# A change to a kernel

A Trainium2 kernel in Tile for eight cores. Each change is traced through the code before it is run; then its result is given, and at the end why.

## The inputs

From the reference program:

~~~python
D_MODEL = 1024
BATCH = 1
SEQ = 1024
DEPTH = 1
N_Q_HEADS = 8
N_KV_HEADS = 2
HEAD_DIM = 64
Q_GROUP = N_Q_HEADS // N_KV_HEADS
ATT_WIDTH = N_Q_HEADS * HEAD_DIM
KV_WIDTH = N_KV_HEADS * HEAD_DIM
WINDOW = 128
ATT_BLOCK = 128
SGU_WIDTH = D_MODEL // 2
SGU_GROUPS = 8
SGU_GROUP_DIM = SGU_WIDTH // SGU_GROUPS
SGU_CHUNK = 128
N_BRANCHES = 2
IN_WIDTH = ATT_WIDTH + 2 * KV_WIDTH + 2 * SGU_WIDTH + N_BRANCHES * D_MODEL
D_FF = 256 * ((8 * D_MODEL // 3 + 255) // 256)
CONV_WIDTH = 3
NORM_EPS = 1e-6
NEG_INF = -1e30
kernel_name = "hybrid_gated_swa_sgu_convffn"
_drawn_inputs = setup_float32
def setup_float32(seed: int = 0) -> dict:
    key = jax.random.key(0)
    ks = jax.random.split(key, 20)
    f32 = jnp.float32
    def nrm(k, shape, scale):
        return jax.random.normal(k, shape, f32) * scale
    return {
        "x": nrm(ks[0], (BATCH, SEQ, D_MODEL), 1.0),
        "mix_norm": 1.0 + nrm(ks[1], (DEPTH, D_MODEL), 0.05),
        "w_in": nrm(ks[2], (DEPTH, D_MODEL, IN_WIDTH), D_MODEL ** -0.5),
        "q_norm": 1.0 + nrm(ks[3], (DEPTH, HEAD_DIM), 0.05),
        "k_norm": 1.0 + nrm(ks[4], (DEPTH, HEAD_DIM), 0.05),
        "sinks": nrm(ks[5], (DEPTH, N_Q_HEADS), 0.5),
        "sgu_norm": 1.0 + nrm(ks[6], (DEPTH, SGU_WIDTH), 0.05),
        "w_s": nrm(ks[7], (DEPTH, SGU_GROUPS, SGU_CHUNK, SGU_CHUNK), SGU_CHUNK ** -0.5),
        "b_s": 1.0 + nrm(ks[8], (DEPTH, SGU_GROUPS, SGU_CHUNK), 0.1),
        "w_oa": nrm(ks[9], (DEPTH, ATT_WIDTH, D_MODEL), ATT_WIDTH ** -0.5),
        "w_ob": nrm(ks[10], (DEPTH, SGU_WIDTH, D_MODEL), SGU_WIDTH ** -0.5),
        "w_out": nrm(ks[11], (DEPTH, D_MODEL, D_MODEL), D_MODEL ** -0.5),
        "ffn_norm": 1.0 + nrm(ks[12], (DEPTH, D_MODEL), 0.05),
        "w_up": nrm(ks[13], (DEPTH, D_MODEL, 2 * D_FF), D_MODEL ** -0.5),
        "conv_w": nrm(ks[14], (DEPTH, CONV_WIDTH, 2 * D_FF), CONV_WIDTH ** -0.5),
        "conv_b": nrm(ks[15], (DEPTH, 2 * D_FF), 0.02),
        "w_down": nrm(ks[16], (DEPTH, D_FF, D_MODEL), D_FF ** -0.5),
    }
def setup_float32(seed=0):
    import zlib
    import numpy as np
    out = dict(_drawn_inputs(seed))
    spreads = {}
    factors = {'q_norm': 7.881, 'k_norm': 8.0, 'sinks': 200.0, 'sgu_norm': 4.398, 'conv_b': 4.12}
    for name, (base, spread) in spreads.items():
        noise = np.random.default_rng([zlib.crc32(name.encode()), seed]).standard_normal(out[name].shape)
        drawn = base * np.exp(spread * noise) if base else spread * noise
        out[name] = __import__('jax').numpy.asarray(drawn.astype(out[name].dtype))
    for name, factor in factors.items():
        out[name] = (out[name] * factor).astype(out[name].dtype)
    return out
def setup_inputs():
    return {k: jnp.asarray(v).astype(jnp.bfloat16) for k, v in setup_float32(0).items()}
~~~

## The kernel

This version passes the check below. Lines that stand in the diff are not repeated here, as marked.

~~~python
import numpy as np
import ml_dtypes
from concourse import bass, mybir
from concourse.kernels.custom_comms.operand import get_peer_info
from concourse.libnrt import ArmIdentity
G = [list(range(8))]
ARMS = [ArmIdentity(k, n=128) for k in range(128)]
PA = {a.logical: a.pa for a in ARMS}
BF = mybir.dt.bfloat16
F32 = mybir.dt.float32
A = mybir.AluOpType
AF = mybir.ActivationFunctionType
# ... lines 13 to 18 stand in the diff
    shape[dim] = n
    return ap.broadcast_to(shape)
def input_shard_spec():
    return {}
def _consts():
    bf = ml_dtypes.bfloat16
    i = np.arange(128)
    m_own = (i[:, None] <= i[None, :]).astype(np.float32)
    big = np.concatenate([np.eye(128), m_own, 1.0 - m_own], 1)
    slopes = 2.0 ** -(np.arange(8) + 1.0)
    feat = np.zeros((8, 128, 22))
    for c in range(8):
        for b in range(2):
            for h in range(4):
                s = slopes[c % 2 * 4 + h]
                feat[c, :, (b * 4 + h) * 2] = -s * (b * 128 + i)
                feat[c, :, (b * 4 + h) * 2 + 1] = s
        for b in range(3):
            feat[c, :, 16 + b * 2] = 1.0
            feat[c, :, 17 + b * 2] = -1e30 if c < 2 and b == 0 else i + (b - 1) * 128.0
    mask = (i[None, :] <= i[:, None]).astype(np.int32)
    ind = np.zeros((4, 2, 128))
    for g in range(4):
        ind[g, g // 2, (g % 2) * 64:(g % 2) * 64 + 64] = 1.0
    return big.astype(bf), feat.reshape(1024, 22).astype(bf), mask, ind.reshape(4, 256).astype(bf)
def kernel(tc, ins, outs):
    nc = tc.nc
    out = outs[0]
    big_h, feat_h, mask_h, ind_h = _consts()
    big_d = nc.inline_tensor(big_h, name="c_big")
    feat_d = nc.inline_tensor(feat_h, name="c_feat")
    mask_d = nc.inline_tensor(mask_h, name="c_mask")
    ind_d = nc.inline_tensor(ind_h, name="c_ind")
    x = ins["x"][0]
    w_in = ins["w_in"][0].rearrange("(a p) f -> p a f", p=128)
    w_oa = ins["w_oa"][0].rearrange("(a p) f -> p a f", p=128)
    w_ob = ins["w_ob"][0].rearrange("(a p) f -> p a f", p=128)
# ... lines 56 to 67 stand in the diff
    SYNC = mybir.DependencyInfo(mybir.DependencyClass.Sync, mybir.DependencyReason.SCHED_ONLY)
    with tc.sbuf_pool(name="sb", bufs=1) as sb, tc.sbuf_pool(name="wp", bufs=22) as wp, \
            tc.psum_pool(name="ps", bufs=8) as ps:
# ... lines 71 to 80 stand in the diff
        def ld_cols(src, off, dyn=None):
            t = wtile([128, 8, 256])
            sl = bass.ds(dyn + off, 256) if dyn is not None else slice(off, off + 256)
            for k in range(2):
# ... lines 85 to 90 stand in the diff
        nc.scalar.dma_start(out=big[:], in_=big_d[:, :])
        ident = big[:, 0:128]
        m_own = big[:, 128:256]
        m_prev = big[:, 256:384]
        prm0 = sb.tile([16, 128], BF, name="prm0")
# ... lines 96 to 103 stand in the diff
        mask = sb.tile([128, 128], mybir.dt.int32, name="mask")
# ... lines 105 to 113 stand in the diff
        nc.sync.dma_start(out=snk[:], in_=bc(ins["sinks"][:, bass.ds(half * 4, 4)], 0, 128))
        ld(xs[0][:], x[bass.ds(prv * 128, 128), :])
        win["sv"] = ld_cols(w_in, 1280, half * 256)
        wsr = sb.tile([128, 4, 128], BF, name="wsr")
        ld(wsr[:], ins["w_s"][0][bass.ds(half * 4, 4)].rearrange("g i j -> i g j"))
        sgg = sb.tile([128, 256], BF, name="sgg")
        nc.sync.dma_start(out=sgg[:], in_=bc(ins["sgu_norm"][:, bass.ds(half * 256, 256)], 0, 128))
# ... lines 121 to 129 stand in the diff
            t = wtile([128, 4, 512])
            for k, hs in enumerate((half, other)):
                ld(t[:, k * 2:k * 2 + 2, :], src[:, bass.ds(hs * 2, 2), bass.ds(half * 512, 512)])
            wab.append(t)
        wo = []
        for n in range(2):
            t = wtile([128, 4, 512])
            for k in range(2):
                ld(t[:, k * 2:k * 2 + 2, :], w_o[:, bass.ds(half * 4 + k * 2, 2), n * 512:(n + 1) * 512])
# ... lines 139 to 159 stand in the diff
        for j in range(6):
            k0, k1 = j * 2, min(j * 2 + 2, NFF)
            t = wtile([128, 2, 1024])
            for k in range(k0, k1):
                ld(t[:, k - k0:k - k0 + 1, :], w_dn[:, bass.ds(half * NFF + k, 1), :])
                wd[k] = t[:, k - k0, :]
        gsr = sb.tile([128, 2], F32, name="gsr")
        yl = sb.tile([128, 2, 2, 256], BF, name="yl")
        yr = sb.tile([128, 2, 2, 256], BF, name="yr")
        xr = sb.tile([128, 2, 512], BF, name="xr")
        hr = sb.tile([128, 8, 128], BF, name="hr")
        hal = sb.tile([128, 2, 16], BF, name="hal")
        dr = sb.tile([128, 2, 512], BF, name="dr")
        evs = [sb.tile([128, 8, b - a], BF, name=f"ev{i}") for i, (a, b) in enumerate(CH)]
# ... lines 174 to 179 stand in the diff
                n *= d
            nc.gpsimd.tensor_scalar(dst, src, eps, None, A.add)
            nc.gpsimd.tensor_tensor(dst, dst, nhalf[:, 0:n], A.pow)
        with tc.collective(replica_groups=G,
                           shared_outs=[gsr[:], yr[:, 0], yr[:, 1], xr[:, 0], xr[:, 1], hr[:], hal[:, 0], hal[:, 1], dr[:, 0], dr[:, 1]]
                           + [e[:] for e in evs],
                           sems=10 + len(CH)) as cc, \
                tc.manual_schedule(engines={E.PE, E.Activation, E.DVE, E.Pool, E.SP}):
            s_gs, s_ya, s_ys, s_x0, s_x1, s_h0, s_ho, s_hp, s_d0, s_d1 = cc.sems[0:10]
            s_o = cc.sems[10:]
            def send(arm, to, dst, src, sem):
                info = get_peer_info(arm.pa, PA[to])
                cc.remote_dma(dst, src, remote_sem=sem, pid=info.peer_pid,
                              routing_id=info.peer_routing_id, dma_engine_mask=info.peer_dma_mask)
            def inc(src, dst):
                return bin(get_peer_info(PA[src], PA[dst]).peer_dma_mask).count("1")
            def pair_send(dst, src, sem):
                for arm in tc.SwitchCoreId(n=128, engines=[E.Pool]):
                    send(arm, arm.logical ^ 1, dst, src, sem)
            hx = sb.tile([128, 8, 3, 128], BF, name="hx")
            pv = sb.tile([128, 104], F32, name="pv")
            xns = {}
            def stats(b):
                xt = xs[b]
                sq = sb.tile([128, 1024], BF, name="scr", tag="scr", bufs=2)
# ... lines 205 to 217 stand in the diff
                for hh in range(2):
                    pt = bank(BF, 512)
                    for a in range(4):
                        c = hh * 4 + a
                        nc.tensor.transpose(pt[:, a * 128:(a + 1) * 128], xn[:, c * 128:(c + 1) * 128], ident)
                    if hh == 0:
                        nc.vector.tensor_tensor(hx[:, 0:4, b, :], pt[:].rearrange("p (a t) -> p a t", a=4),
                                                bc(pv[:, 0:4].unsqueeze(2), 2, 128), A.mult)
# ... lines 226 to 231 stand in the diff
            stats(1)
            stats(2)
            normed(1)
# ... lines 235 to 271 stand in the diff
            kss = sb.tile([128, 3], F32, name="kss")
# ... lines 273 to 282 stand in the diff
                    nc.tensor.matmul(SV[:, b * 256:(b + 1) * 256], hx[:, k, 1 + b, :], win["sv"][:, k, :], start=k == 0, stop=k == 7)
            qT = sb.tile([66, 8, 128], BF, name="qT")
            for g in range(2):
                qTp = bank(BF, 512)
                for hh in range(4):
                    nc.tensor.transpose(qTp[0:66, hh * 128:(hh + 1) * 128], qa[:, g * 4 + hh, :], ident)
                nc.scalar.activation(qT[:, g * 4:g * 4 + 4, :].rearrange("p h t -> p (h t)"), qTp[0:66, :], AF.Identity, scale=qsc[:])
            kTp = bank(BF, 384)
            for j in range(3):
                nc.tensor.transpose(kTp[0:66, j * 128:(j + 1) * 128], ka[:, j, :], ident)
            kT = sb.tile([66, 3, 128], BF, name="kT")
            nc.scalar.copy(kT[:].rearrange("p j t -> p (j t)"), kTp[0:66, :])
            wT = sb.tile([128, 4, 128], BF, name="wT")
            wTp = bank(BF, 512)
            for g in range(4):
                nc.tensor.transpose(wTp[:, g * 128:(g + 1) * 128], wsr[:, g, :], ident)
            nc.vector.tensor_tensor(wT[:], wTp[:].rearrange("p (g i) -> p g i", g=4), bc(m_own.unsqueeze(1), 1, 4), A.mult)
            tg = [sb.tile([128, 4, 256], F32, name=f"tg{s}") for s in range(2)]
            gps = {}
            def gates(s, c):
                gp = bank()
                for t in range(2):
                    for k in range(8):
                        nc.tensor.matmul(gp[:, t * 256:(t + 1) * 256], win["g", s, c][:, k, t * 128:(t + 1) * 128], hx[:, k, 1:3, :],
                                         start=k == 0, stop=k == 7)
                gps[s, c] = gp
            def gtanh(s, c):
                nc.scalar.activation(tg[s][:, c * 2:c * 2 + 2, :].rearrange("p c t -> p (c t)"), gps[s, c][:], AF.Tanh, scale=0.5)
            negm = sb.tile([128, 8], F32, name="negm")
            den = sb.tile([128, 8], F32, name="den")
            es = sb.tile([128, 8], F32, name="es")
            rec = sb.tile([128, 8], F32, name="rec")
            P = sb.tile([128, 8, 128], BF, name="P")
            sps = []
            for b in range(2):
                sp = bank()
                so = bank()
                sps.append((sp, so))
# ... lines 321 to 326 stand in the diff
                sp3 = sp[:].rearrange("p (h t) -> p h t", h=4)
# ... lines 328 to 340 stand in the diff
            gates(0, 0)
            gv = sb.tile([128, 2, 256], F32, name="gv")
            gss = sb.tile([128, 2], F32, name="gss")
            gsq = sb.tile([128, 2, 256], F32, name="scr", tag="scr", bufs=2)
            nc.scalar.activation(gv[:].rearrange("p b c -> p (b c)"), SV[:], AF.Gelu_apprx_tanh)
# ... lines 346 to 359 stand in the diff
            PT3 = PTp[:].rearrange("p (h t) -> p h t", h=8)
            for h in range(8):
                nc.tensor.transpose(PTp[:, h * 128:(h + 1) * 128], P[:, h, :], ident)
            for b in range(2):
# ... lines 364 to 371 stand in the diff
                    o = yp[par * 64:(par + 1) * 64, b * 256:(b + 1) * 256]
                    for j, pt in enumerate((PTv, PTo)):
                        nc.tensor.matmul(o, vb[:, b + j, :], pt[:, b * 4 + par:b * 4 + 4:2, :],
# ... lines 375 to 382 stand in the diff
            rstd(grs[:], grs[:], 512e-6)
            nc.gpsimd.tensor_scalar(grs[:], grs[:], 512.0 ** 0.5, None, A.mult)
            vn = sb.tile([128, 2, 256], BF, name="vn")
            for b in range(2):
                nc.vector.scalar_tensor_tensor(vn[:, b, :], gv[:, b, :], grs[:, b:b + 1], sgg[:], A.mult, A.mult)
            mp = bank()
            for t in range(2):
                nc.tensor.matmul(mp[:, t * 256:(t + 1) * 256], ind[:, t, :], bsp[:], start=t == 0, stop=False, skip_group_check=True)
            for t in range(2):
                for b in range(2):
                    for par in range(2):
                        g = t * 2 + par
                        nc.tensor.matmul(mp[par * 64:(par + 1) * 64, t * 256 + b * 128:t * 256 + (b + 1) * 128],
# ... lines 396 to 403 stand in the diff
                if not rem:
                    mm[s, c] = bank()
                yy = yr if rem else yl
                for t in range(2):
                    for k in range(2):
# ... lines 409 to 427 stand in the diff
                om = bank()
                for k in range(4):
                    nc.tensor.matmul(om[:], mT4[:, k, bass.ds(pother, 1), :], wo[n][:, k, :], start=k == 0, stop=k == 3)
                nc.scalar.copy(xsn[:, n], om[:])
                pair_send(xr[:, n], xsn[:, n], (s_x0, s_x1)[n])
            x2 = sb.tile([128, 1024], F32, name="x2")
            x2b = sb.tile([128, 1024], BF, name="x2b")
            s2 = sb.tile([128, 2], F32, name="s2")
            sq2 = sb.tile([128, 1024], BF, name="scr", tag="scr", bufs=2)
            ow = []
            for n in range(2):
                om = bank()
# ... lines 440 to 445 stand in the diff
            for n in range(2):
# ... lines 447 to 460 stand in the diff
                tp = bank()
                for t in range(4):
# ... lines 463 to 469 stand in the diff
            for arm in tc.SwitchCoreId(n=128, engines=[E.Pool]):
                L = arm.logical
                r = L % 8
                if r % 2 == 0:
                    send(arm, L + 1, hal[:, 1], hl[:], s_ho)
                    nc.gpsimd.tensor_copy(hal[:, 0], hl[:])
                elif r < 7:
                    send(arm, L + 1, hal[:, 1], hl[:], s_ho)
                    send(arm, L + 2, hal[:, 0], hl[:], s_hp)
                if r > 0:
                    cc.wait_inc(s_ho, inc(L - 1, L), acquire=[hal[:, 1]])
                if r > 1 and r % 2 == 1:
                    cc.wait_inc(s_hp, inc(L - 2, L), acquire=[hal[:, 0]])
# ... lines 483 to 488 stand in the diff
            zs = {}
            EARLY = 3
            def up_own(i):
# ... lines 492 to 498 stand in the diff
                        nc.tensor.matmul(zs[v, i][:, 0:132], wup_of[v, i][:, k, :], H[:, k, 0:132], start=k == 0, stop=k == 7)
            def up(i):
                for v in range(2):
                    zs[v, i] = bank()
                    for k in range(8):
                        nc.tensor.matmul(zs[v, i][:, 0:260], wup_of[v, i][:, k, :], H[:, k, :], start=k == 0, stop=k == 7)
            def conv(i):
                cv = []
                for v in range(2):
                    z = zs[v, i][:, 0:260].rearrange("p (s t) -> p s t", s=2)
                    c = 16 + v * NFF + i
                    t0 = sb.tile([128, 2, 128], F32, name=f"t0{v}", tag=f"t0{v}", bufs=3)
                    nc.scalar.activation(t0[:], z[:, :, 2:130], AF.Identity, bias=pv[:, c + 6 * NFF:c + 6 * NFF + 1],
                                         scale=pv[:, c + 4 * NFF:c + 4 * NFF + 1])
                    nc.vector.scalar_tensor_tensor(t0[:], z[:, :, 1:129], pv[:, c + 2 * NFF:c + 2 * NFF + 1], t0[:], A.mult, A.add)
                    nc.vector.scalar_tensor_tensor(t0[:], z[:, :, 0:128], pv[:, c:c + 1], t0[:], A.mult, A.add)
                    cv.append(t0)
                return cv
# ... lines 517 to 523 stand in the diff
            for i in range(NFF):
                if i < EARLY:
                    up_rest(i)
                else:
                    up(i)
                cv = conv(i)
                if prev is not None:
                    glu(i - 1, prev)
                prev = cv
            glu(NFF - 1, prev)
            dsn = sb.tile([128, 2, 512], BF, name="dsn")
            ob = [bank(), bank()]
            for n in range(2):
                for k in range(NFF - 1):
                    nc.tensor.matmul(ob[n][:], gT[:, 0, k, :], wd[k][:, n * 512:(n + 1) * 512], start=k == 0, stop=False)
            for n in range(2):
                nc.tensor.matmul(ob[n][:], gT[:, 0, NFF - 1, :], wd[NFF - 1][:, n * 512:(n + 1) * 512], start=False, stop=True)
                nc.scalar.copy(dsn[:, n], ob[n][:])
                pair_send(dr[:, n], dsn[:, n], (s_d0, s_d1)[n])
            for n in range(2):
                cc.wait_inc((s_d0, s_d1)[n], 16, acquire=[dr[:, n]])
                nc.vector.tensor_tensor(x2[:, n * 512:(n + 1) * 512], x2[:, n * 512:(n + 1) * 512], dr[:, n], A.add)
            for ci, (a, b) in enumerate(CH):
                o = bank(F32, b - a)
                for k in range(NFF):
                    nc.tensor.matmul(o[:], gT[:, 1, k, :], wd[k][:, a:b], start=k == 0, stop=k == NFF - 1)
                yt = sb.tile([128, b - a], BF, name=f"yt{ci}")
                nc.vector.tensor_tensor(yt[:], o[:], x2[:, a:b], A.add)
                for arm in tc.SwitchCoreId(n=128, engines=[E.Pool, E.SP]):
                    L = arm.logical
                    r = L % 8
                    send(arm, L - r, evs[ci][:, r, :], yt[:], s_o[ci])
                    if r == 0:
                        cc.wait_inc(s_o[ci], sum(inc(L + j, L) for j in range(8)), acquire=[evs[ci][:]])
                        nc.sync.dma_start(out=out[0].rearrange("(r p) f -> p r f", r=8)[:, :, a:b], in_=evs[ci][:])
~~~

## The check

Each version is built for the chip and then run in the instruction-level simulator with its race detector on. The run must end, and the outputs must be finite and agree with the reference within bounds. A version can fail by a data race, a semaphore race, a deadlock, NaN or inf, wrong values, a read of memory that it has not written, or a refusal by the build. The simulator fills memory that was never written with NaN and refuses most reads of bytes that still belong to an earlier tile. Tile gives a tile its slot at its first write; tiles of one tag take their slots in the order in which the code first writes them, while other ready work may be reordered; a deadlock over slots is found when the kernel is built.

## Change 1, to the kernel above

~~~diff
--- before.py
+++ after.py
@@ -13,6 +13,7 @@
 AX = mybir.AxisListType
 NFF = 11
 LIM = 4
+NWARM = 12
 CH = [(0, 256), (256, 512), (512, 768), (768, 1024)]
 def bc(ap, dim, n):
     shape = list(ap.shape)
@@ -56,12 +57,6 @@
     w_o = ins["w_out"][0].rearrange("(a p) f -> p a f", p=128)
     w_up = ins["w_up"][0].rearrange("(a p) f -> p a f", p=128)
     w_dn = ins["w_down"][0].rearrange("(a p) f -> p a f", p=128)
-    pid = nc.sync.partition_id()
-    half = pid % 2
-    other = (half + 1) % 2
-    pair0 = (pid + 8 - half) % 8
-    pair1 = (pair0 + 1) % 8
-    prv = (pair0 + 7) % 8
     phalf = nc.tensor.partition_id() % 2
     pother = (phalf + 1) % 2
     E = mybir.EngineType
@@ -71,10 +66,10 @@
         def bank(dt=F32, n=512):
             return ps.tile([128, n], dt, name="bank", tag="bank")
         loads = []
-        def ld(out, in_):
+        def ld(out, in_, lim=LIM):
             i = nc.sync.dma_start(out=out, in_=in_)
-            if len(loads) >= LIM:
-                tc.add_manual_dep(i.ins, loads[-LIM].ins.name, SYNC, reason="bounded queue")
+            if len(loads) >= lim:
+                tc.add_manual_dep(i.ins, loads[-lim].ins.name, SYNC, reason="bounded queue")
             loads.append(i)
         def wtile(shape):
             return wp.tile(shape, BF, name="wchunk", tag="wchunk")
@@ -85,6 +80,14 @@
                 ld(t[:, k * 4:(k + 1) * 4, :], src[:, k * 4:(k + 1) * 4, sl])
             return t
         xs = [sb.tile([128, 1024], BF, name=f"x{b}") for b in range(3)]
+        win = {}
+        win["kv"] = ld_cols(w_in, 512)
+        pid = nc.sync.partition_id()
+        half = pid % 2
+        pair0 = (pid + 8 - half) % 8
+        pair1 = (pair0 + 1) % 8
+        prv = (pair0 + 7) % 8
+        other = (half + 1) % 2
         ld(xs[1][:], x[bass.ds(pair0 * 128, 128), :])
         ld(xs[2][:], x[bass.ds(pair1 * 128, 128), :])
         big = sb.tile([128, 384], BF, name="big")
@@ -96,8 +99,8 @@
         prm = sb.tile([88, 128], BF, name="prm")
         nc.scalar.dma_start(out=prm0[0:8, :], in_=ins["mix_norm"][0].rearrange("(a f) -> a f", f=128))
         nc.scalar.dma_start(out=prm0[8:16, :], in_=ins["ffn_norm"][0].rearrange("(a f) -> a f", f=128))
-        cw = ins["conv_w"][0].rearrange("t (v h f) -> t v h f", v=2, h=2)
-        cb = ins["conv_b"][0].rearrange("(v h f) -> v h f", v=2, h=2)
+        cw = ins["conv_w"][0].rearrange("t (v h i f) -> (t v) h i f", v=2, h=2, f=128)
+        cb = ins["conv_b"][0].rearrange("(v h i f) -> v h i f", v=2, h=2, f=128)
         gqk = sb.tile([64, 2], BF, name="gqk")
         nc.scalar.dma_start(out=gqk[:, 0:1], in_=ins["q_norm"][0].rearrange("(d o) -> d o", o=1))
         nc.scalar.dma_start(out=gqk[:, 1:2], in_=ins["k_norm"][0].rearrange("(d o) -> d o", o=1))
@@ -105,9 +108,7 @@
         nc.scalar.dma_start(out=mask[:], in_=mask_d[:, :])
         ind = sb.tile([4, 2, 128], BF, name="ind")
         nc.scalar.dma_start(out=ind[:], in_=ind_d[:, :].rearrange("g (t c) -> g t c", t=2))
-        win = {}
         win["q"] = ld_cols(w_in, 0, half * 256)
-        win["kv"] = ld_cols(w_in, 512)
         feat = sb.tile([128, 22], BF, name="feat")
         nc.sync.dma_start(out=feat[:], in_=feat_d[bass.ds(pid * 128, 128), :])
         snk = sb.tile([128, 4], BF, name="snk")
@@ -121,9 +122,8 @@
         bsp = sb.tile([4, 2, 128], BF, name="bsp")
         for b in range(2):
             nc.sync.dma_start(out=bsp[:, b, :], in_=ins["b_s"][0][bass.ds(half * 4, 4), :])
-        win["g", 0, 0] = ld_cols(w_in, 1792, half * 512)
         win["su"] = ld_cols(w_in, 768, half * 256)
-        for s, c in ((0, 1), (1, 0), (1, 1)):
+        for s, c in ((0, 0), (0, 1), (1, 0), (1, 1)):
             win["g", s, c] = ld_cols(w_in, 1792 + s * 1024 + c * 256, half * 512)
         wab = []
         for src in (w_oa, w_ob):
@@ -139,21 +139,16 @@
             wo.append(t)
         xo = sb.tile([128, 1024], BF, name="xo")
         ld(xo[:], x[bass.ds(pid * 128, 128), :])
-        for t in range(3):
-            for v in range(2):
-                nc.sync.dma_start(out=prm[(t * 2 + v) * NFF:(t * 2 + v + 1) * NFF, :],
-                                  in_=cw[t, v][bass.ds(half, 1)].rearrange("o (i f) -> (o i) f", f=128))
-        for v in range(2):
-            nc.sync.dma_start(out=prm[(6 + v) * NFF:(7 + v) * NFF, :],
-                              in_=cb[v][bass.ds(half, 1)].rearrange("o (i f) -> (o i) f", f=128))
+        nc.sync.dma_start(out=prm[0:66, :].rearrange("(g i) f -> g i f", g=6), in_=cw[:, bass.ds(half, 1)].rearrange("g o i f -> g (o i) f"))
+        nc.sync.dma_start(out=prm[66:88, :].rearrange("(g i) f -> g i f", g=2), in_=cb[:, bass.ds(half, 1)].rearrange("g o i f -> g (o i) f"))
         wup_of = {}
         for j in range(6):
             nt = min(2, NFF - j * 2)
             for v in range(2):
                 t = wtile([128, 8, 256])
                 off = v * 2816 + j * 256
-                for k in range(2):
-                    ld(t[:, k * 4:k * 4 + 4, 0:128 * nt], w_up[:, k * 4:k * 4 + 4, bass.ds(half * 1408 + off, 128 * nt)])
+                for k in range(4):
+                    ld(t[:, k * 2:k * 2 + 2, 0:128 * nt], w_up[:, k * 2:k * 2 + 2, bass.ds(half * 1408 + off, 128 * nt)])
                 for i in range(nt):
                     wup_of[v, j * 2 + i] = t[:, :, i * 128:(i + 1) * 128]
         wd = {}
@@ -174,6 +169,11 @@
         nc.gpsimd.memset(hal[:], 0.0)
         nhalf = sb.tile([128, 8], F32, name="nhalf")
         nc.gpsimd.memset(nhalf[:], -0.5)
+        epsc = sb.tile([128, 2], F32, name="epsc")
+        nc.gpsimd.memset(epsc[:], 1e-6)
+        def lnexp(dst, src, scale, bias):
+            nc.scalar.activation(dst, src, AF.Ln, scale=scale, bias=bias)
+            nc.scalar.activation(dst, dst, AF.Exp, scale=-0.5)
         def rstd(dst, src, eps):
             n = 1
             for d in list(dst.shape)[1:]:
@@ -205,13 +205,13 @@
                 ss = sb.tile([128, 2], F32, name=f"ss{b}")
                 nc.scalar.activation(sq[:, 0:512], xt[:, 0:512], AF.Square, accum_out=ss[:, 0:1])
                 nc.vector.scalar_tensor_tensor(sq[:, 512:1024], xt[:, 512:1024], 1.0, xt[:, 512:1024], A.mult, A.mult, accum_out=ss[:, 1:2])
+                nc.vector.tensor_scalar(ss[:, 1:2], ss[:, 1:2], 1.0 / 1024, 1e-6, A.mult, A.add)
                 r = sb.tile([128, 1], F32, name=f"r{b}")
-                nc.gpsimd.tensor_tensor(r[:], ss[:, 0:1], ss[:, 1:2], A.add)
-                rstd(r[:], r[:], 1024e-6)
+                lnexp(r[:], ss[:, 0:1], 1.0 / 1024, ss[:, 1:2])
                 xns[b] = r
             def normed(b):
                 xn = sb.tile([128, 1024], BF, name="xn", tag="xn", bufs=2)
-                nc.vector.tensor_scalar(xn[:], xs[b][:], xns[b][:], 32.0, A.mult, A.mult)
+                nc.vector.tensor_scalar(xn[:], xs[b][:], xns[b][:], None, A.mult)
                 xns[b] = xn
             def transp(b):
                 xn = xns[b]
@@ -226,6 +226,12 @@
                     else:
                         for a in range(4):
                             nc.scalar.activation(hx[:, 4 + a, b, :], pt[:, a * 128:(a + 1) * 128], AF.Identity, scale=pv[:, 4 + a:5 + a])
+            nc.scalar.preload_act_table_set("natural_log_exp_and_others")
+            wz = sb.tile([128, 512], BF, name="wz")
+            nc.gpsimd.memset(wz[:], 0.0)
+            wb = bank()
+            for i in range(NWARM):
+                nc.tensor.matmul(wb[:], wz[:, 0:128], wz[:], start=True, stop=True)
             pT = bank(BF, 128)
             nc.tensor.transpose(pT[:, 0:16], prm0[:], ident[0:16, 0:16])
             nc.vector.tensor_copy(pv[:, 0:16], pT[:, 0:16])
@@ -235,37 +241,40 @@
             normed(2)
             transp(1)
             transp(2)
-            QQ = bank()
-            for b in range(2):
-                for k in range(8):
-                    nc.tensor.matmul(QQ[:, b * 256:(b + 1) * 256], hx[:, k, 1 + b, :], win["q"][:, k, :], start=k == 0, stop=k == 7)
-            q4 = QQ[:].rearrange("p (h d) -> p h d", h=8)
             KV = bank()
             wkv = win["kv"][:].rearrange("p k (c h d) -> p k c h d", c=2, h=2)
             def kv(b):
                 for k in range(8):
                     nc.tensor.matmul(KV[:, b * 128:(b + 1) * 128], hx[:, k, b, :], wkv[:, k, :, bass.ds(phalf, 1), :], start=k == 0, stop=k == 7)
+            kv(1)
+            kv(2)
             stats(0)
             normed(0)
+            QQ = bank()
+            for b in range(2):
+                for k in range(8):
+                    nc.tensor.matmul(QQ[:, b * 256:(b + 1) * 256], hx[:, k, 1 + b, :], win["q"][:, k, :], start=k == 0, stop=k == 7)
+            q4 = QQ[:].rearrange("p (h d) -> p h d", h=8)
             qsq = sb.tile([128, 8, 64], F32, name="scr", tag="scr", bufs=2)
             qss = sb.tile([128, 8], F32, name="qss")
-            nc.scalar.activation(qsq[:], q4, AF.Square)
             transp(0)
-            kv(1)
-            kv(2)
             kv(0)
-            nc.vector.tensor_reduce(qss[:], qsq[:], AX.X, A.add)
-            qrs = sb.tile([128, 8], F32, name="qrs")
-            rstd(qrs[:], qss[:], 64e-6)
             qa = sb.tile([128, 8, 66], BF, name="qa")
             ka = sb.tile([128, 3, 66], BF, name="ka")
             nc.gpsimd.tensor_copy(qa[:, :, 64:66], feat[:, 0:16].rearrange("p (h e) -> p h e", h=8))
             nc.gpsimd.tensor_copy(ka[:, :, 64:66], feat[:, 16:22].rearrange("p (c e) -> p c e", c=3))
             qsc = sb.tile([66, 1], F32, name="qsc")
             nc.gpsimd.memset(qsc[:], 1.0)
-            nc.vector.scalar_tensor_tensor(qsc[0:64, :], gqk[:, 0:1], 8.0, gqk[:, 1:2], A.mult, A.mult)
+            nc.gpsimd.tensor_tensor(qsc[0:64, :], gqk[:, 0:1], gqk[:, 1:2], A.mult)
+            nc.gpsimd.tensor_scalar(qsc[0:64, :], qsc[0:64, :], 0.125, None, A.mult)
             snf = sb.tile([128, 4], F32, name="snf")
+            nsn = sb.tile([128, 4], F32, name="nsn")
             nc.gpsimd.tensor_copy(snf[:], snk[:])
+            nc.gpsimd.tensor_scalar(nsn[:], snk[:], -1.0, None, A.mult)
+            nc.scalar.activation(qsq[:], q4, AF.Square)
+            nc.vector.tensor_reduce(qss[:], qsq[:], AX.X, A.add)
+            qrs = sb.tile([128, 8], F32, name="qrs")
+            lnexp(qrs[:], qss[:], 1.0 / 64, epsc[:, 0:1])
             nc.vector.tensor_tensor(qa[:, :, 0:64], q4, bc(qrs[:].unsqueeze(2), 2, 64), A.mult)
             kv4 = KV[:, 0:384].rearrange("p (j c d) -> p j c d", j=3, c=2)
             ksq = sb.tile([128, 3, 64], F32, name="scr", tag="scr", bufs=2)
@@ -273,10 +282,10 @@
             nc.scalar.activation(ksq[:], kv4[:, :, 0, :], AF.Square)
             nc.vector.tensor_reduce(kss[:], ksq[:], AX.X, A.add)
             krs = sb.tile([128, 3], F32, name="krs")
-            rstd(krs[:], kss[:], 64e-6)
+            lnexp(krs[:], kss[:], 1.0 / 64, epsc[:, 0:1])
+            nc.vector.tensor_tensor(ka[:, :, 0:64], kv4[:, :, 0, :], bc(krs[:].unsqueeze(2), 2, 64), A.mult)
             vb = sb.tile([128, 3, 64], BF, name="vb")
             nc.scalar.copy(vb[:], kv4[:, :, 1, :])
-            nc.vector.tensor_tensor(ka[:, :, 0:64], kv4[:, :, 0, :], bc(krs[:].unsqueeze(2), 2, 64), A.mult)
             SV = bank()
             for b in range(2):
                 for k in range(8):
@@ -321,6 +330,11 @@
                 for hh in range(4):
                     nc.tensor.matmul(sp[:, hh * 128:(hh + 1) * 128], qT[:, b * 4 + hh, :], kT[:, b, :], start=True, stop=True)
                     nc.tensor.matmul(so[:, hh * 128:(hh + 1) * 128], qT[:, b * 4 + hh, :], kT[:, b + 1, :], start=True, stop=True)
+            UT = bank()
+            for t in range(2):
+                for k in range(8):
+                    nc.tensor.matmul(UT[:, t * 256:(t + 1) * 256], win["su"][:, k, t * 128:(t + 1) * 128], hx[:, k, 1:3, :],
+                                     start=k == 0, stop=k == 7)
             for b in range(2):
                 sp, so = sps[b]
                 hs = slice(b * 4, b * 4 + 4)
@@ -328,13 +342,14 @@
                 nc.vector.copy_predicated(sp3, bc(mask[:].unsqueeze(1), 1, 4), so[:].rearrange("p (h t) -> p h t", h=4))
                 mx = sb.tile([128, 4], F32, name=f"mx{b}")
                 nc.vector.tensor_reduce(mx[:], sp3, AX.X, A.max)
-                nc.vector.tensor_tensor(mx[:], mx[:], snf[:], A.max)
-                nc.vector.tensor_scalar(negm[:, hs], mx[:], -1.0, None, A.mult)
-                nc.vector.tensor_tensor(es[:, hs], snf[:], mx[:], A.subtract)
+                nc.vector.scalar_tensor_tensor(negm[:, hs], mx[:], -1.0, nsn[:], A.mult, A.min)
+                nc.vector.tensor_tensor(es[:, hs], snf[:], negm[:, hs], A.add)
                 for hh in range(4):
                     h = b * 4 + hh
                     nc.scalar.activation(P[:, h, :], sp[:, hh * 128:(hh + 1) * 128], AF.Exp, bias=negm[:, h:h + 1], accum_out=den[:, h:h + 1])
                 nc.scalar.activation(es[:, hs], es[:, hs], AF.Exp)
+            for b in range(2):
+                hs = slice(b * 4, b * 4 + 4)
                 nc.vector.tensor_tensor(den[:, hs], den[:, hs], es[:, hs], A.add)
                 nc.vector.reciprocal(rec[:, hs], den[:, hs])
                 nc.vector.tensor_tensor(P[:, hs, :], P[:, hs, :], bc(rec[:, hs].unsqueeze(2), 2, 128), A.mult)
@@ -346,14 +361,11 @@
             for b in range(2):
                 nc.scalar.activation(gsq[:, b, :], gv[:, b, :], AF.Square, accum_out=gss[:, b:b + 1])
             pair_send(gsr[:], gss[:], s_gs)
-            UT = bank()
-            for t in range(2):
-                for k in range(8):
-                    nc.tensor.matmul(UT[:, t * 256:(t + 1) * 256], win["su"][:, k, t * 128:(t + 1) * 128], hx[:, k, 1:3, :],
-                                     start=k == 0, stop=k == 7)
             uT = sb.tile([128, 512], BF, name="uT")
             nc.scalar.activation(uT[:], UT[:], AF.Gelu_apprx_tanh)
             gtanh(0, 0)
+            gates(0, 1)
+            gtanh(0, 1)
             PTp = bank(BF, 1024)
             PTo = sb.tile([128, 8, 128], BF, name="PTo")
             PTv = sb.tile([128, 8, 128], BF, name="PTv")
@@ -364,8 +376,8 @@
                 hs = slice(b * 4, b * 4 + 4)
                 nc.vector.tensor_tensor(PTo[:, hs], PT3[:, hs], bc(m_own.unsqueeze(1), 1, 4), A.mult)
                 nc.vector.tensor_tensor(PTv[:, hs], PT3[:, hs], bc(m_prev.unsqueeze(1), 1, 4), A.mult)
-            gates(0, 1)
-            gtanh(0, 1)
+            gates(1, 0)
+            gtanh(1, 0)
             yp = bank()
             for b in range(2):
                 for par in range(2):
@@ -375,8 +387,8 @@
                                          start=j == 0, stop=j == 1, skip_group_check=True)
             nc.vector.tensor_copy(yl[:, 0].rearrange("p t (b i) -> p b t i", b=2), yp[:].rearrange("p (b t i) -> p b t i", b=2, t=2))
             pair_send(yr[:, 0], yl[:, 0], s_ya)
-            gates(1, 0)
-            gtanh(1, 0)
+            gates(1, 1)
+            gtanh(1, 1)
             cc.wait_inc(s_gs, 16, acquire=[gsr[:]])
             grs = sb.tile([128, 2], F32, name="grs")
             nc.gpsimd.tensor_tensor(grs[:], gss[:], gsr[:], A.add)
@@ -396,8 +408,6 @@
                                          vn[:, b, g * 64:(g + 1) * 64], wT[:, g, :], start=False, stop=True, skip_group_check=True)
             nc.vector.tensor_tensor(yl[:, 1].rearrange("p t i -> p (t i)"), mp[:], uT[:], A.mult)
             pair_send(yr[:, 1], yl[:, 1], s_ys)
-            gates(1, 1)
-            gtanh(1, 1)
             mT = sb.tile([128, 4, 256], BF, name="mT")
             mm = {}
             def merge(s, c, rem):
@@ -409,19 +419,24 @@
                         nc.tensor.matmul(mm[s, c][:, t * 256:(t + 1) * 256],
                                          wab[s][:, rem * 2 + k, (c * 2 + t) * 128:(c * 2 + t + 1) * 128], yy[:, s, k, :],
                                          start=(not rem) and t == 0 and k == 0, stop=rem == 1 and k == 1, skip_group_check=True)
-            for s in range(2):
-                for c in range(2):
-                    merge(s, c, 0)
+            zz = {}
+            def gated(s, c):
+                z = sb.tile([128, 512], F32, name="mz", tag="mz", bufs=4)
+                nc.vector.scalar_tensor_tensor(z[:], tg[s][:, c * 2:c * 2 + 2, :].rearrange("p c t -> p (c t)"), 1.0, mm[s, c][:], A.add, A.mult)
+                zz[s, c] = z
+            for c in range(2):
+                merge(0, c, 0)
             cc.wait_inc(s_ya, 16, acquire=[yr[:, 0]])
+            for c in range(2):
+                merge(0, c, 1)
+                gated(0, c)
+            for c in range(2):
+                merge(1, c, 0)
             cc.wait_inc(s_ys, 16, acquire=[yr[:, 1]])
             for c in range(2):
-                part = []
-                for s in range(2):
-                    merge(s, c, 1)
-                    z = sb.tile([128, 512], F32, name="mz", tag="mz", bufs=3)
-                    nc.vector.scalar_tensor_tensor(z[:], tg[s][:, c * 2:c * 2 + 2, :].rearrange("p c t -> p (c t)"), 1.0, mm[s, c][:], A.add, A.mult)
-                    part.append(z)
-                nc.vector.tensor_tensor(mT[:, c * 2:c * 2 + 2, :].rearrange("p c t -> p (c t)"), part[0][:], part[1][:], A.add)
+                merge(1, c, 1)
+                gated(1, c)
+                nc.vector.tensor_tensor(mT[:, c * 2:c * 2 + 2, :].rearrange("p c t -> p (c t)"), zz[0, c][:], zz[1, c][:], A.add)
             mT4 = mT[:].rearrange("p k (b t) -> p k b t", b=2)
             xsn = sb.tile([128, 2, 512], BF, name="xsn")
             for n in range(2):
@@ -440,6 +455,7 @@
                 for k in range(4):
                     nc.tensor.matmul(om[:], mT4[:, k, bass.ds(phalf, 1), :], wo[n][:, k, :], start=k == 0, stop=k == 3)
                 ow.append(om)
+            nc.scalar.preload_act_table_set("abs_reciprocal_sqrt_and_small")
             cT = bank(BF, 128)
             nc.tensor.transpose(cT[:, 0:88], prm[:], ident[0:88, 0:88])
             nc.scalar.copy(pv[:, 16:104], cT[:, 0:88])
@@ -447,14 +463,18 @@
                 sl = slice(n * 512, (n + 1) * 512)
                 cc.wait_inc((s_x0, s_x1)[n], 16, acquire=[xr[:, n]])
                 nc.vector.scalar_tensor_tensor(x2[:, sl], xr[:, n], 0.5, xo[:, sl], A.mult, A.add)
+            for n in range(2):
+                sl = slice(n * 512, (n + 1) * 512)
                 nc.vector.scalar_tensor_tensor(x2[:, sl], ow[n][:], 0.5, x2[:, sl], A.mult, A.add)
                 nc.scalar.activation(sq2[:, sl], x2[:, sl], AF.Square, accum_out=s2[:, n:n + 1])
+                if n == 0:
+                    nc.gpsimd.tensor_scalar(s2[:, 0:1], s2[:, 0:1], 1.0 / 1024, 1e-6, A.mult, A.add)
                 nc.vector.tensor_copy(x2b[:, sl], x2[:, sl])
             r2 = sb.tile([128, 1], F32, name="r2")
-            nc.gpsimd.tensor_tensor(r2[:], s2[:, 0:1], s2[:, 1:2], A.add)
-            rstd(r2[:], r2[:], 1024e-6)
+            nc.scalar.activation(r2[:], s2[:, 1:2], AF.Abs_reciprocal_sqrt, scale=1.0 / 1024, bias=s2[:, 0:1])
+            nc.scalar.preload_act_table_set("silu_and_others")
             dg = sb.tile([128, 128], BF, name="dg")
-            nc.vector.tensor_scalar(dg[:], ident, r2[:], 32.0, A.mult, A.mult)
+            nc.vector.tensor_scalar(dg[:], ident, r2[:], None, A.mult)
             H = sb.tile([128, 8, 260], BF, name="H")
             hs_ = sb.tile([128, 8, 128], BF, name="hsend")
             for n in range(2):
@@ -463,7 +483,6 @@
                     nc.tensor.matmul(tp[:, t * 128:(t + 1) * 128], x2b[:, (n * 4 + t) * 128:(n * 4 + t + 1) * 128], dg[:], start=True, stop=True)
                 nc.vector.tensor_tensor(hs_[:, n * 4:n * 4 + 4, :], tp[:].rearrange("p (a t) -> p a t", a=4),
                                         bc(pv[:, 8 + n * 4:12 + n * 4].unsqueeze(2), 2, 128), A.mult)
-                nc.scalar.copy(H[:, n * 4:n * 4 + 4, 132:260], hs_[:, n * 4:n * 4 + 4, :])
             pair_send(hr[:], hs_[:], s_h0)
             hl = sb.tile([128, 16], BF, name="hl")
             nc.gpsimd.tensor_copy(hl[:].rearrange("p (a t) -> p a t", a=8), hs_[:, :, 126:128])
@@ -483,6 +502,7 @@
             cc.wait_inc(s_h0, 16, acquire=[hr[:]])
             for s in range(2):
                 nc.vector.tensor_copy(H[:, :, s * 130:s * 130 + 2], hal[:, s].rearrange("p (a t) -> p a t", a=8))
+            nc.vector.tensor_copy(H[:, :, 132:260], hs_[:])
             nc.vector.tensor_copy(H[:, 0:4, 2:130], hr[:, 0:4, :])
             nc.scalar.copy(H[:, 4:8, 2:130], hr[:, 4:8, :])
             gT = sb.tile([128, 2, NFF, 128], BF, name="gT")
@@ -492,7 +512,7 @@
                 for v in range(2):
                     zs[v, i] = bank()
                     for k in range(8):
-                        nc.tensor.matmul(zs[v, i][:, 132:260], wup_of[v, i][:, k, :], H[:, k, 132:260], start=k == 0, stop=k == 7)
+                        nc.tensor.matmul(zs[v, i][:, 132:260], wup_of[v, i][:, k, :], hs_[:, k, :], start=k == 0, stop=k == 7)
             def up_rest(i):
                 for v in range(2):
                     for k in range(8):
@@ -517,7 +537,7 @@
             def glu(i, cv):
                 sg = sb.tile([128, 2, 128], F32, name="sg", tag="sg", bufs=2)
                 nc.scalar.activation(sg[:], cv[0][:], AF.Silu)
-                nc.vector.tensor_tensor(gT[:, :, i, :], sg[:], cv[1][:], A.mult)
+                nc.gpsimd.tensor_tensor(gT[:, :, i, :], sg[:], cv[1][:], A.mult)
             for i in range(EARLY):
                 up_own(i)
             prev = None
~~~

### Trace

1. The diff, hunk by hunk.
   - `NWARM = 12`. The id registers move below the first load. `ld` gains `lim`, with default LIM.
   - `win["kv"]` loads first, and `win["su"]` now comes before the gate weights. This touches tag `wchunk` (22 slots) and the SP queue.
   - Eight `prm` loads become two, through `cw` and `cb` views, `cw` with a joint `(t v)` dim. Each `w_up` chunk loads in four parts instead of two.
   - New tiles are `epsc`, `nsn` and `wz`, and `mz` goes from 3 to 4 buffers. A new bank `wb` takes 12 matmuls.
   - `rstd` becomes `lnexp` for x, q and k; r2 uses `Abs_reciprocal_sqrt`. Three table preloads are added.
   - The KV matmuls of `kv(1)` and `kv(2)` precede QQ. UT and the gates move earlier, and the merges are regrouped.
   - `up_own` reads `hs_`, `H[:, :, 132:260]` is filled later by DVE, and the gated product moves to Pool.

2. Names. `win = {}` stands before `win["kv"] = ld_cols(w_in, 512)`, whose `dyn` is None, so no id is needed yet. `half`, `pair0`, `pair1`, `prv` and `other` are set before `ld(xs[1][:], ...)`, the first line that uses one. Columns 512:768 are K and V, 128 each. This closes.

3. Weight slots. The tiles are kv, q, sv, su, four gates, two wab and two wo, which makes 12, then 12 for `w_up` and 6 for `w_down`, 30 in all. Could the 8 reuses wait in a circle? The first eight tiles are last read by the kv, QQ, SV, UT and gate matmuls. Those PE instructions need only tiles 1 to 8 and the small loads, all issued before tile 23. Doubling the `w_up` parts changes only the bounded-queue links, which point backwards. No cycle.

4. The `prm` loads. `conv_w[0]` is [3, 5632]. With v=2, h=2 and f=128, i is 11; t steps 5632 and v steps 2816, so `(t v)` is one dim of 6. The slice over `half` steps 1408 = 11*128, so `(o i)` merges. The source is [6, 11, 128] and the destination `prm[0:66]` is seen as 6 x 11 rows. Row (t*2+v)*11+i matches the old `prm[(t * 2 + v) * NFF:...]`. The bias gives 2 x 11 = 22 rows at 66:88. All 88 rows that `nc.tensor.transpose(cT[:, 0:88], prm[:], ...)` reads are named.

5. Is that destination legal? Its second dim steps whole partitions. The Trainium skill's DMA page warns that such an SBUF-side pattern builds and runs, but that the chip takes the partition from dim 0 only and applies later steps inside that row; a destination walked through a DGE shape register is exempt. Taken that way, rows such as 1 to 10 would stay unwritten and the transpose would read them. The g and i steps (11 rows and 1 row) do form one dense run of 66 partitions, so in flat indexing every row lands rightly. Which reading the simulator follows, and how the pattern is lowered, is not in the printed code. This stays open as a real risk.

6. Space, in bytes per partition, padded to 32.
   - `wp` is 22 x 4096 = 90112. The tiles from xs to xo add 12672, giving 102784. The tiles from gsr to dr add 10336, giving 113120.
   - evs is 16384, giving 129504. nhalf to pv is 6624, giving 136128. scr, ss, r, xn and wz are 9408, giving 145536.
   - qss to wT is 5920, giving 151456. tg to vn is 18688, giving 170144. mT and mz are 10240, giving 180384.
   - xsn to hl is 12672, with x2 and r2 on the slots of the earlier tiles of the same names, giving 193056. gT, t0, sg, dsn and yt are 17920, giving 210976.
   - The growth is 2048 + 1024 + 32 + 32 = 3136, from 207840.

   The SBUF page puts the usable space at about 208 KiB, about 1,800 bytes more than this sum. Without padding the sum is 210476, which fits too. The stated limit is approximate, so the margin is thin.

7. Norm algebra. Old x: (ss+1024e-6)^-0.5 * 32. New: `ss[:, 1:2]` becomes s/1024+1e-6 and serves as the Ln bias, with `ss[:, 0:1]` scaled by 1/1024; Exp with scale -0.5 gives the same rsqrt, and the 32 is gone from `normed`. For q and k the old factors were each 1/8 of the unit norm with `qsc` 8; now they are unit with `qsc` 0.125, since 8/64 = 0.125. Rows 64:66 of `qsc` keep 1.0 from the memset. `epsc` is written by Pool before use. For r2, `s2[:, 0:1]` becomes s/1024+1e-6 on Pool while ACT writes the other column; the result is rsqrt(mean+eps), and `dg` drops its 32. Values agree.

8. Softmax. `negm = min(-mx, -sn)` equals -max(mx, sn), and `es = snf + negm` equals the old difference. `nsn` is written by Pool from `snk`. The split loop reads `den` and `es` after both ACT writers. This closes.

9. PSUM slots.
   - By the score stage wb, pT, the transposes, KV and QQ have readers earlier than any later PE need, and wb has no reader.
   - Live banks are SV, four scores, UT, gates(0,0) and gates(0,1): exactly eight. PTp, which is 1024 x 2 bytes or one bank, needs a release. The `sp` scores end with the Exp instructions, the `so` scores with `copy_predicated` on DVE, and SV ends with Gelu on ACT; none needs a later PE instruction.
   - Then g10, yp, g11, mp and the four mm banks each drain through ACT or DVE. The three early `up_own` trips take 6 banks, and trip 3 takes 2 more, eight in all; conv(0) frees two for trip 4. No deadlock.

10. Accumulation flags. In KV, `kv(0)` starts after kv(1) and kv(2) have finished, and `first_mm` clears bits, not data. In mm only t=0, k=0 of the local part starts; the remote part adds to bits set by the local part in the same bank. UT runs its two groups one after the other. This closes.

11. Merge and semaphores. Sends s_ya and s_ys both precede the wait on s_ya, and s_gs is sent before its wait. Each still has one 16-count wait. `gated(0, c)` follows the remote part after `cc.wait_inc(s_ya, ...)`. At most three `mz` tiles are live at once, and bufs=4 holds them.

12. H. `up_own` reads `hs_[:, k, :]`, 128 columns, written by DVE for both halves. `up_rest` reads `H[:, k, 0:132]`: hal at 0:2 and 130:132, hr at 2:130. `up(3)` reads all 260, and `nc.vector.tensor_copy(H[:, :, 132:260], hs_[:])` fills the last 128 before it. The product on Pool uses only SBUF (`sg`, `cv[1]`, `gT`), so Pool's lack of PSUM does not matter.

13. ACT tables. Square, Identity and Copy are said to be filler in every set, and Ln with Exp share the preloaded set. A load is placed where a function is missing. The Trainium skill does not name the reciprocal-sqrt set.

14. Weighing. Order, slots, semaphores and algebra hold. Two places stand out: the split partition dim of `prm`, left undecided, and a space sum near the limit. The riskiest new access is the `prm` write; in flat indexing `prm[0:66, :].rearrange("(g i) f -> g i f", g=6)` covers just the rows needed. The forecast is a narrow pass, with a build refusal for space as the next likeliest result.

Verdict before the run: it passes the check (chance of passing: 56 in 100).

### Result

The version read memory that it had not written, or went out of bounds.

~~~text
concourse.bass_interp.WorkerFailure: Worker process crashed during simulation: 1 (exit code 1), 2 (exit code 1), 3 (exit code 1), 4 (exit code 1), 5 (exit code 1), 6 (exit code 1), 7 (exit code 1), 8 (exit code 1)
Worker 1 raised ValueError: prm_118: access pattern [[1408, 6], [1, 1408]] at element offset 0, with 2-byte elements, spans bytes [0, 2816) of each partition, counted from the tensor's first byte there, but the tensor's bytes there are [0, 256). On trn2 a run past the end does not wrap into the next partition: it lands on whatever is allocated after the tensor in the same one. Keep the access inside the tensor, or allocate one tensor that covers the whole range
(The other workers' errors are in this exception's `raised`, and on stderr.)
~~~

## Trying a fix

Step 5 found this. The rows-of-eleven view of `prm` became `[[1408, 6], [1, 1408]]`: 11*128 elements merged, so 2816 bytes are walked where a row has 256. The bias load repeats the slip. Each group needs its own destination whose dim 0 is the partitions.

~~~diff
--- before.py
+++ after.py
@@ -140,6 +140,8 @@
         xo = sb.tile([128, 1024], BF, name="xo")
         ld(xo[:], x[bass.ds(pid * 128, 128), :])
-        nc.sync.dma_start(out=prm[0:66, :].rearrange("(g i) f -> g i f", g=6), in_=cw[:, bass.ds(half, 1)].rearrange("g o i f -> g (o i) f"))
-        nc.sync.dma_start(out=prm[66:88, :].rearrange("(g i) f -> g i f", g=2), in_=cb[:, bass.ds(half, 1)].rearrange("g o i f -> g (o i) f"))
+        for g in range(6):
+            nc.sync.dma_start(out=prm[g * NFF:(g + 1) * NFF, :], in_=cw[g][bass.ds(half, 1)].rearrange("o i f -> (o i) f"))
+        for g in range(2):
+            nc.sync.dma_start(out=prm[(6 + g) * NFF:(7 + g) * NFF, :], in_=cb[g][bass.ds(half, 1)].rearrange("o i f -> (o i) f"))
         wup_of = {}
         for j in range(6):
~~~

Each load now has an [11, 128] destination and a source of the same shape. Six weight groups and two bias groups name rows 0:66 and 66:88, as the eight loads of the passing version did, so no pattern leaves its row. No tile is added, and the workers started, so the space sum was accepted. What remains is a fault behind this one, in the new tables, the regrouped banks or the Pool product; steps 7 to 12 make that unlikely. Chance of passing: 84 in 100.

The patched version passed the check.

The pass confirms that with eight loads, each into its own block of NFF rows, no access leaves its row and no second fault shows in the simulator; the patched version was not run on a chip. The patch cures the fault. It gives up the merging of eight loads into two. "Each group needs its own destination" is too strong: the rule asks only that dim 0 alone carry the partitions. The bias load was mended untested by itself.

## Why change 1 failed

The deciding rule comes from the DMA page of the Trainium skill: an SBUF operand takes its partitions from dim 0 only, and a later dim runs on inside the same partition. Before the change each load wrote one block of NFF rows, with the partitions in dim 0 and 128 elements after it.

On a chip the data would be misplaced too: the DMA page states that such a pattern builds, runs and lands in unrelated SBUF bytes, measured on trn2.

The trace in hindsight. Step 5 reached the right line and the right rule and left it open as a real risk, but did not multiply it out. It noted that g and i "do form one dense run of 66 partitions, so in flat indexing every row lands rightly", and step 14 rested the pass on that. Flat indexing is exactly what the DMA page rejects: its row names an SBUF tensor viewed as `(k p) f -> p k f`, says that the data is mis-addressed, and exempts only a destination walked through a shape register, which no printed line sets up. The size of the overrun could be multiplied out before any run. Step 4 also called the destination matched on flat rows alone.

Step 6 left space close to the limit, and step 14 made a refusal for space the next likeliest result. The failing version got past the build into the simulator, and the patched version, with the same tiles, passed. Step 9 counted eight live banks and named the instructions that free the first of them; the patched version's pass agrees that no deadlock arises there. Step 13 said that Square is filler in every table set; the ScalarE page names relu, copy, identity and abs as such filler, so for Square the claim was unsupported, though the fault does not turn on it.

To carry over. When an SBUF-side access pattern, as source or destination, has had its tile's partition dim split, take the partitions from dim 0 alone, work out how far the later dims reach in elements from their starting column, and compare that with one partition's row. Anything beyond it is out of bounds, however densely the rows would lie in flat indexing; a DMA destination walked through a shape register is the exception that step 5 names.
